# A change to a kernel

A Trainium2 kernel in Tile. Each change is traced through the code before it is run; then its result is given, and at the end why.

## The inputs

From the reference program:

~~~python
D_MODEL = 1024
BATCH = 1
SEQ = 256
DEPTH = 2
D_FF = 2816
CHUNK = 128
A_GROUPS = 4
A_GROUP_CH = 128
A_HALF = A_GROUPS * A_GROUP_CH
N_HEADS = 8
HEAD_DIM = 64
ATT_W = N_HEADS * HEAD_DIM
IDX_HEADS = 8
IDX_DIM = 64
TOPK_MAX = 256
Q_BLOCK = 128
ROPE_THETA = 10000.0
EPS = 1e-6
SPLIT_SIZES = (A_HALF, A_HALF, ATT_W, ATT_W, ATT_W, IDX_HEADS * IDX_DIM, IDX_DIM, IDX_HEADS, D_MODEL, D_MODEL)
SPLIT_POINTS = tuple(int(v) for v in np.cumsum(SPLIT_SIZES)[:-1])
N_IN = int(sum(SPLIT_SIZES))
N_HEADS_2 = 4
BRANCH_WIDTH = N_HEADS_2 * HEAD_DIM
N_BRANCHES = 4
RMS_EPS = 1e-6
DSW_PATTERNS = ((128, 1), (512, 4), (2048, 16))
MLA_Q_RANK = 192
MLA_KV_RANK = 128
MLA_NOPE_DIM = 64
MLA_ROPE_DIM = 32
MLA_V_DIM = 64
NSA_CMP_BLOCK = 32
NSA_CMP_STRIDE = 16
NSA_CMP_HIDDEN = 128
NSA_SEL_BLOCK = 64
NSA_TOP_N = 16
NSA_WINDOW = 512
NSA_KV_DIM = 64
NSA_FORCE_SCORE = 1e9
N_ALIBI_HEADS = 8
D_IN = sum(w for _, w in IN_SPLITS)
_drawn_inputs = setup_inputs
def setup_inputs(seed=0):
    out = dict(first_inputs(seed))
    for name, value in second_inputs(seed + 1).items():
        if name != "x":
            out[name + "_2"] = value
    return out
def setup_inputs(seed=0):
    import zlib
    import numpy as np
    out = dict(_drawn_inputs(seed))
    spreads = {}
    factors = {'b_gate': 7.769,
     'gmlp_ln_g': 4.687,
     'gmlp_ln_b': 8.0,
     'mla_q_norm_2': 8.0,
     'mla_kv_norm_2': 7.045,
     'nsa_pos_2': 4.08,
     'nsa_b1_2': 8.0,
     'nsa_b2_2': 8.0,
     'b_merge_2': 8.0}
    for name, (base, spread) in spreads.items():
        noise = np.random.default_rng([zlib.crc32(name.encode()), seed]).standard_normal(out[name].shape)
        drawn = base * np.exp(spread * noise) if base else spread * noise
        out[name] = __import__('jax').numpy.asarray(drawn.astype(out[name].dtype))
    for name, factor in factors.items():
        out[name] = (out[name] * factor).astype(out[name].dtype)
    return out
~~~

## The kernel

This version passes the check below. Parts that the changes do not touch are left out, as marked.

~~~python
import math
from contextlib import ExitStack
import numpy as np
import concourse.bass as bass
import concourse.tile as tile
from concourse import mybir
F32 = mybir.dt.float32
F32R = mybir.dt.float32r
BF16 = mybir.dt.bfloat16
AF = mybir.ActivationFunctionType
ALU = mybir.AluOpType
AX = mybir.AxisListType
D = 1024
T = 256
P = 128
DFF = 2816
DEPTH = 2
EPS = 1e-6
NEG = -1e30
PICKED = -2e38
CH = 2048
R = np.arange
def _tiles(k):
    return [(a, min(P, k - a)) for a in range(0, k, P)]
def _block_chunks(out, key, name, idx, rows, cols):
    per = CH // len(cols)
    if per >= len(rows) > 4:
        per = 4
# ... lines 29 to 55 left out
def _plan():
    out = []
    k8 = _tiles(D)
    def ffn(s, l):
        for b in range(11):
            cols = np.concatenate([b * 256 + R(256), DFF + b * 256 + R(256)])
            _block_chunks(out, (s, l, "gu", b), f"ffn{s}_w_gu", (l,), k8, cols)
        for cb in range(2):
# ... lines 64 to 66 left out
        for n, cols in L1_BLOCKS:
            _block_chunks(out, ("m", l, n), "w_in", (l,), k8, cols)
        for cb in range(2):
            _block_chunks(out, ("m", l, "pa", cb), "w_pa", (l,), _tiles(512), cb * 512 + R(512))
            _block_chunks(out, ("m", l, "pb", cb), "w_pb", (l,), _tiles(512), cb * 512 + R(512))
        for cb in range(2):
# ... lines 73 to 75 left out
        for n, cols in L2_BLOCKS:
# ... lines 77 to 84 left out
        for cb in range(2):
            _block_chunks(out, ("s", l, "out", cb), "w_out_2", (l,), k8, cb * 512 + R(512))
    return out
PLAN = _plan()
def _pack_weights(inputs):
    flat = np.empty(sum(P * len(rows) * len(cols) for _, _, _, rows, cols in PLAN), np.float32)
    at = 0
    for _, name, idx, rows, cols in PLAN:
# ... lines 93 to 108 left out
def _tables():
# ... lines 110 to 114 left out
    mult = (dist <= 128) * 1 + (dist % 4 == 0) * 1 + (dist % 16 == 0) * 1
# ... lines 116 to 119 left out
    t = R(T).reshape(2, P).T
    dc = t[:, :, None] - (R(15) * 16 + 31)[None, None, :]
    tcmp = np.stack([np.where(dc >= 0, -float(c) * dc, NEG) for c in sc], axis=2)
    strict = np.zeros((P, 384))
    strict[:, :P] = np.where(i[:, None] < i[None, :], 0.0, NEG)
    strict[:, 256:] = strict[:, :P]
# ... lines 126 to 132 stand in the diff
    n = -(-v.shape[-1] // P)
    if n * P != v.shape[-1]:
        v = np.concatenate([v, np.zeros(n * P - v.shape[-1], v.dtype)])
    return v.reshape(n, P).T
def _pack_cols(inp):
    parts = []
    for l in range(DEPTH):
        for n in ("ffn1_norm", "mix_norm", "ffn2_norm", "norm_g_2", "mla_q_norm_2", "mla_kv_norm_2"):
            parts.append((f"{n}{l}", _cols(inp[n][l])))
        parts.append((f"bs{l}", inp["gmlp_b_s"][l].T))
        parts.append((f"b1{l}", inp["nsa_b1_2"][l].T))
        parts.append((f"b2k{l}", np.concatenate([inp["nsa_b2_2"][l, 0]] * 2)[:, None]))
        pos = inp["nsa_pos_2"][l].reshape(2, 16, P)
        parts.append((f"pos{l}", np.concatenate([pos[0].T, pos[1].T], axis=1)))
        w2 = inp["nsa_w2_2"][l]
# ... lines 148 to 154 stand in the diff
    def __getitem__(self, k):
        return self.tiles[k // 2][:, k % 2]
class K:
    def __init__(self, nc, tc, ctx, t, cols_at, tabs_at, stop):
        self.nc, self.tc, self.t, self.stop = nc, tc, t, stop
        self.cols_at, self.tabs_at = cols_at, tabs_at
        pool = lambda n, b, **k: ctx.enter_context(tc.tile_pool(name=n, bufs=b, **k))
        self.const = pool("const", 1)
        self.w = pool("w", 4)
        self.s = pool("s", 2)
        self.big = pool("big", 1)
# ... lines 166 to 168 left out
        at = 0
        for i, (key, _, _, rows, cols) in enumerate(PLAN):
# ... lines 171 to 173 left out
        self.ready = {}
        self.n = 0
    def acc(self):
        self.n += 1
        return self.psA.tile([P, 512], F32, tag="acc", name=f"acc{self.n}")
    def misc(self):
        self.n += 1
        return self.psB.tile([P, 512], F32, tag="misc", name=f"misc{self.n}")
# ... lines 182 to 190 stand in the diff
    def col(self, name):
        a, n = self.cols_at[name]
        return self.cols[:, a:a + n]
    def tab(self, name):
# ... lines 195 to 201 stand in the diff
        i = self.next_chunk
        if i >= len(PLAN):
            return
        self.next_chunk += 1
        key, _, _, rows, cols = PLAN[i]
        n = len(rows) * len(cols)
# ... lines 208 to 223 stand in the diff
        while self.next_chunk <= min(i + self.AHEAD, len(PLAN) - 1):
            self.emit_chunk()
        return self.ready.pop(key)
    def chunks(self, key):
        c = 0
        while key + (c,) in self.pos:
            yield c, PLAN[self.pos[key + (c,)][0]]
            c += 1
    def gemm(self, key, xh, xl):
        nc = self.nc
        plan = list(self.chunks(key))
        nk = sum(len(p[3]) for _, p in plan)
        N = len(plan[0][1][4])
# ... lines 237 to 249 stand in the diff
        nc = self.nc
        m = len(parts[0])
# ... lines 252 to 258 stand in the diff
        tmp = self.tl([P, 2], "rt", 2)
        if m == 2:
            nc.gpsimd.tensor_tensor(tmp, ss[:, 0], ss[:, 1], op=ALU.add)
        else:
            tmp = ss[:, 0]
        ms = self.tl([P, 2], "rm", 2)
# ... lines 265 to 281 stand in the diff
                g = gain[:, j + kk:j + kk + 1]
                nc.scalar.activation(xh[:, kk], v[:, kk], AF.Copy, scale=g)
                nc.vector.scalar_tensor_tensor(xl[:, kk], v[:, kk], g, xh[:, kk].bitcast(F32),
                                               op0=ALU.mult, op1=ALU.subtract)
        else:
            nc.scalar.activation(xh, v, AF.Copy, scale=scale)
            nc.vector.scalar_tensor_tensor(xl, v, scale, xh.bitcast(F32), op0=ALU.mult, op1=ALU.subtract)
        return xh, xl
    def heads_t(self, src, n=4, rows=P, scales=(1.0, 1.0)):
        nc = self.nc
        out = []
        for j in range(0, n, 2):
            tp = self.misc()
# ... lines 295 to 314 stand in the diff
                    nc.vector.tensor_tensor(y, ps[t], x[t][cb], op=ALU.add)
                new[t][cb] = y
        return new
    def softmax_pv(self, t, nh, score, bias, scale, v, y_of):
        nc = self.nc
        nk = P * (t + 1)
        mx = self.tl([P, nh], f"mx{nh}", 3)
        sums = self.tl([P, nh], f"sm{nh}", 4)
        order = [h for g in range(0, nh, 4) for h in (g, g + 2, g + 1, g + 3)]
        sb = {}
        for j in range(0, nh, 2):
            ps = self.misc().rearrange("p (h k) -> p h k", h=2)
# ... lines 327 to 333 stand in the diff
                                               scale=-scale, scalar=3e38, accum_out=mx[:, h:h + 1])
        for h in order:
            nc.scalar.activation(sb[h], sb[h], AF.Exp, bias=mx[:, h:h + 1], scale=-1.0, accum_out=sums[:, h:h + 1])
        blocks = [(h, kt) for h in order for kt in range(t + 1)]
        for b0 in range(0, len(blocks), 4):
            tp = self.misc()
# ... lines 340 to 346 stand in the diff
        rs = self.tl([P, nh], f"rs{nh}", 4)
        nc.vector.reciprocal(rs, sums)
        return rs
    def rope(self, dst, src, r, table, t, nh, d):
        nc = self.nc
        half = d // 2
        tb = table.rearrange("p (t c) -> p t c", t=2)[:, t]
# ... lines 354 to 361 stand in the diff
        return a, b
    def ffn(self, x, s, l):
        nc = self.nc
        xh, xl = self.norm_t(x, self.col(f"ffn{s}_norm{l}"))
        r = self.rrms(x, D)
        ah, al = Pairs([]), Pairs([])
        for b in range(11):
            ps = self.gemm((s, l, "gu", b), xh, xl)
            a = []
            for t in range(2):
                sg = self.t1("sg")
# ... lines 373 to 376 left out
            h, lo = self.split_pair(lambda k, t: a[t][:, (k % 2) * P:(k % 2 + 1) * P], None, 2 * b)
# ... lines 378 to 380 left out
    def mixer1(self, x, l):
        nc = self.nc
        xh, xl = self.norm_t(x, self.col(f"mix_norm{l}"))
        r = self.rrms(x, D)
        rt = lambda t: r[:, t:t + 1]
        big = self.big
# ... lines 387 to 398 stand in the diff
        for t in range(2):
            a, b = self.rope(None, ps[t].rearrange("p (h d) -> p h d", d=64), rt(t), rope64, t, 5, 64)
            nc.vector.tensor_add(qi[t][:, 0:4], a[:, 0:4], b[:, 0:4])
            nc.vector.tensor_add(ki[t], a[:, 4:5].to_broadcast([P, 2, 64]), b[:, 4:5].to_broadcast([P, 2, 64]))
        ps = self.gemm(("m", l, "qib"), xh, xl)
# ... lines 404 to 415 left out
        bias = []
        for t in range(2):
            nk = P * (t + 1)
            cz = causal[:, (1 - t) * P:]
            sc = None
            for j0, s in ((0, 0), (0, 1), (2, 0), (2, 1)):
                ps2 = self.misc().rearrange("p (s k) -> p s k", s=2)[:, :, :nk]
                sl = slice(s * 64, (s + 1) * 64)
# ... lines 424 to 430 stand in the diff
                    new = self.t1("sc")
                    nc.vector.scalar_tensor_tensor(new[:, :nk], rl[:, j, :nk], wi[:, t, h:h + 1],
                                                   cz if sc is None else sc, op0=ALU.mult, op1=ALU.add)
                    sc = new[:, :nk]
            for _ in range(8):
                m8 = self.tl([P, 8], "m8", 2)
# ... lines 437 to 441 left out
            nc.vector.tensor_scalar(drop[:, :nk], sc, 0.5 * PICKED, NEG, op0=ALU.is_gt, op1=ALU.mult)
            bt = self.t1("bias")
            nc.vector.tensor_add(bt[:, :nk], drop[:, :nk], cz)
            bias.append(bt[:, :nk])
        def roped(name):
            ps = self.gemm(("m", l, name), xh, xl)
# ... lines 448 to 454 stand in the diff
        q = roped("q")
        qt = self.heads_t(lambda j, t: q[t][:, 2 * j:2 * j + 2])
        k = roped("k")
        kt_ = self.heads_t(lambda j, t: k[t][:, 2 * j:2 * j + 2])
        u, va, v = [], [], []
# ... lines 460 to 466 stand in the diff
        for t in range(2):
            st = self.tl([P, 6], "bn", 2)
            nc.vector.bn_stats(st, va[t])
            mv = self.tl([P, 2], "mv", 2)
            nc.vector.bn_aggr(mv, st)
            ve = self.tl([P, 1], "ve", 2)
# ... lines 473 to 488 stand in the diff
                                               op0=ALU.add, op1=ALU.mult)
            ya.append(y)
        yb = []
        for t in range(2):
            yps = self.misc()
            def score(h, o, t=t):
                s = slice(64 * (h % 2), 64 * (h % 2) + 64)
                nc.tensor.matmul(o, qt[h // 2][s, t * P:(t + 1) * P], kt_[h // 2][s, :P * (t + 1)],
                                 start=True, stop=True)
# ... lines 498 to 518 stand in the diff
        for cb in range(2):
# ... lines 520 to 538 stand in the diff
    def mixer2(self, x, l, first):
        nc = self.nc
        big = self.big
        if first:
            g = self.tl([P, 8], "fg", 1)
            nc.vector.tensor_mul(g, self.col("norm_g_2" + str(l)), self.col("final_norm"))
            xh, xl = self.norm_t(x, g)
            r1 = self.rrms(x, D)
            fn = [self.bcast_row(self.t["final_norm"][c * 512:(c + 1) * 512], 512, "fn") for c in range(2)]
# ... lines 548 to 554 stand in the diff
            r2 = self.rrms(x, D)
            r = self.tl([P, 2], "r12", 1)
            nc.gpsimd.tensor_tensor(r, r1, r2, op=ALU.mult)
        else:
            xh, xl = self.norm_t(x, self.col("norm_g_2" + str(l)))
            r = self.rrms(x, D)
# ... lines 561 to 576 stand in the diff
            src = ps[t][:, 364:492].rearrange("p (c d) -> p c d", c=2)
            nc.scalar.activation(z, src[:, :, None, :].to_broadcast([P, 2, 2, 64]), AF.Copy, scale=rt(t))
            kv2.append(z)
        rq = self.rrms([[p0[t][:, :192]] for t in range(2)], 192)
        rkv = self.rrms([[p0[t][:, 192:320]] for t in range(2)], 128)
        tq = self.misc()
        for t in range(2):
            nc.tensor.transpose(tq[:, t * P:(t + 1) * P], p0[t][:, 0:128], self.ident)
        for t in range(2):
            nc.tensor.transpose(tq[:64, T + t * P:T + (t + 1) * P], p0[t][:, 128:192], self.ident)
        tk = self.misc()
# ... lines 588 to 594 stand in the diff
        nc.scalar.activation(ckt, tk[:, :T], AF.Copy, scale=kg[:, 0:1])
        bq, bk, bv = [], [], []
        rope32 = self.tab("rope32")
        for t in range(2):
            sl = slice(t * P, (t + 1) * P)
            pq = self.misc()[:, :384]
            nc.tensor.matmul(pq, cqt[:, 0, sl], uq[0], start=True, stop=False)
# ... lines 602 to 614 stand in the diff
            nc.vector.tensor_add(y[:, :, 64:], a.to_broadcast([P, 4, 32]), b.to_broadcast([P, 4, 32]))
            bk.append(y)
            y = self.t1("bv")
            nc.scalar.activation(y, pk[:, 256:], AF.Copy, scale=rkv[:, t:t + 1])
            bv.append(y)
        bqt = self.heads_t(lambda j, t: bq[t][:, j], rows=96)
        bkt = self.heads_t(lambda j, t: bk[t][:, j], rows=96)
# ... lines 622 to 626 left out
        hid = self.tl([P, 2, 16], "hid", 1)
        hps = self.misc()
        for c in range(2):
            blk = self.t1("blk", (P, 16, 15))
            for par in range(2):
                s = slice(par * 64, par * 64 + 64)
# ... lines 633 to 639 stand in the diff
                                 start=(q == 0), stop=(q == 15))
        for c in range(2):
            nc.vector.tensor_scalar(hid[:, c, :15], hps[:, c * 16:c * 16 + 15], self.col(f"b1{l}")[:, c:c + 1], None,
                                    op0=ALU.add)
        h15 = hid[:, :, :15]
        t1 = self.tl([P, 2, 15], "ge1", 1)
        nc.vector.tensor_mul(t1, h15, h15)
        t2 = self.tl([P, 2, 15], "ge2", 1)
        nc.vector.tensor_scalar(t2, t1, 0.044715, 1.0, op0=ALU.mult, op1=ALU.add)
# ... lines 649 to 651 left out
        nc.scalar.activation(t4, t3, AF.Tanh, scale=math.sqrt(2.0 / math.pi))
# ... lines 653 to 662 left out
        kct = self.tl([P, 15], "kct", 1)
        nc.vector.tensor_scalar(kct, cps[:, 0:15], self.col(f"b2k{l}")[:, 0:1], None, op0=ALU.add)
        for h in range(4):
            s = slice(32 * h, 32 * h + 32)
            nc.vector.tensor_tensor(self.vblk[s, h * 64:(h + 1) * 64], cps[s, 64:128], b2v[s], op=ALU.add)
# ... lines 668 to 674 stand in the diff
            nc.scalar.activation(z[:, 0], ps[t][:, 448:512], AF.Copy, scale=rt(t))
            nc.scalar.activation(z[:, 1], ps[t][:, 384:448], AF.Copy, scale=rt(t))
            ksd.append(z)
        cqk = self.heads_t(lambda j, t: ksd[t] if j == 3 else p1[t][:, (0, 128, 384)[j]:(128, 256, 512)[j]])
        def qk_t(name, qscale):
# ... lines 680 to 686 stand in the diff
        sg = {}
# ... lines 688 to 703 stand in the diff
        def plain(i, score, bias, scale, v):
            out = []
            for t in range(2):
                yps = self.misc()
                rs = self.softmax_pv(t, 4, lambda h, o, t=t: score(h, o, t),
                                     lambda h, t=t: bias(h)[:, (1 - t) * P:], scale, v,
                                     lambda h, yps=yps: yps[:, h * 64:(h + 1) * 64])
# ... lines 711 to 723 left out
        tcmp = self.tab("tcmp").rearrange("p (t h n) -> p t h n", t=2, h=4)
        yc = []
        for t in range(2):
            tsl = slice(t * P, (t + 1) * P)
            gc = self.tl([P, 4, 3], "gc", 2)
            gth = self.tl([P, 12], "gct", 2)
# ... lines 730 to 732 left out
            for s in range(2):
                sps = self.misc()
                sl = slice(64 * s, 64 * s + 64)
# ... lines 736 to 759 left out
            parts = [(oc, rc)]
            for b in range(2):
                yps = self.misc()
# ... lines 763 to 766 left out
                rs = self.softmax_pv(t, 4, score, lambda h, t=t: tcc[:, h, (1 - t) * P:], 0.125,
                                     lambda h, kt, b=b: p1[kt][:, 256 + b * 64:320 + b * 64],
                                     lambda h, yps=yps: yps[:, h * 64:(h + 1) * 64])
# ... lines 770 to 783 left out
            nc.vector.tensor_mul(y, total, sg[2, t])
            yc.append(y)
        finish(2, yc)
        aqk = qk_t("aqk", 1.0)
# ... lines 788 to 833 stand in the diff
        mh, ml = Pairs([]), Pairs([])
        m = [[None, None], [None, None]]
        for what, i in MERGE_ORDER:
            for cb in range(2):
                if what == "m":
# ... lines 839 to 862 stand in the diff
    def run(self):
        nc, t = self.nc, self.t
        x = [[None, None], [None, None]]
# ... lines 866 to 879 stand in the diff
        self.negones = self.const.tile([P, P], F32, name="negones")
        nc.gpsimd.memset(self.negones, -1.0)
# ... lines 882 to 888 stand in the diff
        nc.gpsimd.memset(self.vblk, 0.0)
        self.pcmp = []
        for i in range(2):
            y = self.const.tile([P, 4, 32], F32, name=f"pcmp{i}")
            nc.gpsimd.memset(y, 0.0)
            self.pcmp.append(y)
# ... lines 895 to 900 left out
        lo, hi = self.stop
        if lo:
            first = [i for i, p in enumerate(PLAN) if p[0][:2] == STEP_KEYS[lo]][0]
            self.next_chunk = first
        for s in steps[lo:hi]:
            x = s(x)
        out = t["out"][0]
        if hi == len(steps):
            r = self.rrms(x, D)
# ... lines 910 to 916 stand in the diff
            for c in range(2):
# ... lines 918 to 920 left out
def build(inputs, stop=(0, 8)):
    import concourse.bacc as bacc
    inp = {n: np.asarray(a) for n, a in inputs.items()}
    tabs, cols = _tables(), _pack_cols(inp)
    tabs_at, cols_at = {}, {}
    for parts, at in ((tabs, tabs_at), (cols, cols_at)):
# ... lines 927 to 930 left out
    w1 = inp["nsa_w1_2"].reshape(DEPTH, 2, 16, P, P).transpose(0, 1, 3, 2, 4).reshape(DEPTH, 2, P, 16 * P)
# ... lines 932 to 954 left out
~~~

## The check

Each version is built for the chip and then run in the instruction-level simulator with its race detector on. The run must end, and the outputs must be finite and agree with the reference within bounds. A version can fail by a data race, a semaphore race, a deadlock, NaN or inf, wrong values, a read of memory that it has not written, or a refusal by the build. The simulator fills memory that was never written with NaN and refuses most reads of bytes that still belong to an earlier tile. Tile gives a tile its slot at its first write; tiles of one tag take their slots in the order in which the code first writes them, while other ready work may be reordered; a deadlock over slots is found when the kernel is built.

## Change 1, to the kernel above

~~~diff
--- before.py
+++ after.py
@@ -126,7 +126,7 @@
     tri = np.where(i[:, None] >= i[None, :], -1.0, 0.0)
     parts = [("ident", np.eye(P)), ("causal", causal), ("rope64", _rope_table(64).reshape(P, -1)),
              ("rope32", _rope_table(32).reshape(P, -1)), ("ta", ta.reshape(P, -1)), ("tc", tc.reshape(P, -1)),
-             ("tcmp", tcmp.reshape(P, -1)), ("strict", strict), ("tri", tri)]
+             ("tcmp", tcmp.reshape(P, -1)), ("tri", tri), ("strict", strict)]
     return [(n, np.ascontiguousarray(a.reshape(P, -1), dtype=np.float32)) for n, a in parts]
 def _cols(v):
     v = np.asarray(v)
@@ -148,7 +148,10 @@
         parts.append((f"w2{l}", np.concatenate([w2[0], w2[0], w2[1]], axis=1)))
     parts.append(("final_norm", _cols(inp["final_norm"])))
     return parts
-N2, N1 = 38, 12
+STORE = {"x": 6, "xt": 8, "m": 11, "e": 11, "g": 11, "a": 7, "mg": 4}
+N1 = 14
+SPLIT = 1024
+NRAW, NSPLIT = 3, 3
 class Pairs:
     def __init__(self, tiles):
         self.tiles = tiles
@@ -182,9 +185,9 @@
     def tl(self, shape, tag, bufs=2, dt=F32, pool=None):
         self.n += 1
         return (pool or self.s).tile(shape, dt, tag=tag, name=f"{tag}_{self.n}", bufs=bufs)
-    def t2(self, name, shape=(P, 512), dt=F32):
+    def t2(self, name, role, shape=(P, 512), dt=F32):
         self.n += 1
-        return self.big.tile(list(shape), dt, tag="t2", name=f"{name}_{self.n}", bufs=N2)
+        return self.big.tile(list(shape), dt, tag=role, name=f"{name}_{self.n}", bufs=STORE[role])
     def t1(self, name, shape=(P, 256), dt=F32):
         self.n += 1
         return self.big.tile(list(shape), dt, tag="t1", name=f"{name}_{self.n}", bufs=N1)
@@ -195,7 +198,7 @@
         a, n = self.tabs_at[name]
         return self.tabs[:, a:a + n]
     def bcast_row(self, src, n, name):
-        x = self.t2(name, (P, n))
+        x = self.t2(name, "e", (P, n))
         self.nc.gpsimd.dma_start(x, bass.AP(tensor=src.tensor, offset=src.offset, ap=[[0, P], [1, n]]))
         return x
     def emit_chunk(self):
@@ -208,16 +211,23 @@
         at = self.pos[key][1]
         nc = self.nc
         with self.tc.high_priority():
-            raw = self.w.tile([P, CH], F32, tag="raw", name=f"raw{i}", bufs=4)
+            raw = self.w.tile([P, CH], F32, tag="raw", name=f"raw{i}", bufs=NRAW)
             src = self.t["weights"]
             nc.sync.dma_start(raw[:, :n], bass.AP(tensor=src.tensor, offset=src.offset + at, ap=[[n, P], [1, n]]))
-            hi = self.w.tile([P, CH], F32R, tag="hi", name=f"hi{i}", bufs=4)
-            lo = self.w.tile([P, CH], F32R, tag="lo", name=f"lo{i}", bufs=4)
-            nc.scalar.activation(hi[:, :n], raw[:, :n], AF.Copy)
-            nc.vector.tensor_sub(lo[:, :n], raw[:, :n], hi[:, :n].bitcast(F32))
-        shape = dict(k=len(rows))
-        self.ready[key] = (hi[:, :n].rearrange("p (k c) -> p k c", **shape),
-                           lo[:, :n].rearrange("p (k c) -> p k c", **shape))
+            per = max(1, SPLIT // len(cols))
+            parts = []
+            for k0 in range(0, len(rows), per):
+                k1 = min(k0 + per, len(rows))
+                m = (k1 - k0) * len(cols)
+                x = raw[:, k0 * len(cols):k1 * len(cols)]
+                hi = self.w.tile([P, SPLIT], F32R, tag="hi", name=f"hi{i}_{k0}", bufs=NSPLIT)
+                lo = self.w.tile([P, SPLIT], F32R, tag="lo", name=f"lo{i}_{k0}", bufs=NSPLIT)
+                nc.scalar.activation(hi[:, :m], x, AF.Copy)
+                nc.vector.tensor_sub(lo[:, :m], x, hi[:, :m].bitcast(F32))
+                for k in range(k1 - k0):
+                    sl = slice(k * len(cols), (k + 1) * len(cols))
+                    parts.append((hi[:, sl], lo[:, sl]))
+        self.ready[key] = parts
     AHEAD = 3
     def take(self, key):
         i = self.pos[key][0]
@@ -237,13 +247,12 @@
         ps = [self.acc()[:, :N] for _ in range(2)]
         k = 0
         for c, (_, _, _, rows, _) in plan:
-            hi, lo = self.take(key + (c,))
-            for j in range(len(rows)):
+            for hi, lo in self.take(key + (c,)):
                 for t in range(2):
                     sl = slice(t * P, (t + 1) * P)
-                    nc.tensor.matmul(ps[t], xh[k][:, sl], hi[:, j], start=(k == 0), stop=False)
-                    nc.tensor.matmul(ps[t], xh[k][:, sl], lo[:, j], start=False, stop=False)
-                    nc.tensor.matmul(ps[t], xl[k][:, sl], hi[:, j], start=False, stop=(k == nk - 1))
+                    nc.tensor.matmul(ps[t], xh[k][:, sl], hi, start=(k == 0), stop=False)
+                    nc.tensor.matmul(ps[t], xh[k][:, sl], lo, start=False, stop=False)
+                    nc.tensor.matmul(ps[t], xl[k][:, sl], hi, start=False, stop=(k == nk - 1))
                 k += 1
         return ps
     def rrms(self, parts, width, mult=None):
@@ -252,7 +261,7 @@
         ss = self.tl([P, m, 2], "ss", 2)
         for c in range(m):
             for t in range(2):
-                junk = self.t2("junk")
+                junk = self.t2("junk", "a")
                 x = parts[t][c]
                 nc.scalar.activation(junk[:, :x.shape[-1]], x, AF.Square, accum_out=ss[:, c, t:t + 1])
         r = self.tl([P, 2], "r", 3)
@@ -265,17 +274,17 @@
         nc.gpsimd.tensor_scalar(ms, tmp, 1.0 / width, EPS, op0=ALU.mult, op1=ALU.add)
         nc.gpsimd.tensor_tensor(r, ms, self.neghalf, op=ALU.pow)
         return r
-    def split_t(self, src, gain, nk, scale=1.0):
-        hl = [self.split_pair(src, gain, j, scale) for j in range(0, nk, 2)]
+    def split_t(self, src, gain, nk, scale=1.0, role="m"):
+        hl = [self.split_pair(src, gain, j, scale, role) for j in range(0, nk, 2)]
         return Pairs([h for h, _ in hl]), Pairs([l for _, l in hl])
-    def split_pair(self, src, gain, j, scale=1.0):
+    def split_pair(self, src, gain, j, scale=1.0, role="m"):
         nc = self.nc
         tp = self.misc()
         for kk in range(2):
             for t in range(2):
                 nc.tensor.transpose(tp[:, kk * T + t * P:kk * T + (t + 1) * P], src(j + kk, t), self.ident)
-        xh = self.t2("xh", (P, 2, T), F32R)
-        xl = self.t2("xl", (P, 2, T), F32R)
+        xh = self.t2("xh", {"n": "m"}.get(role, role), (P, 2, T), F32R)
+        xl = self.t2("xl", {"m": "e", "n": "m"}.get(role, role), (P, 2, T), F32R)
         v = tp.rearrange("p (k t) -> p k t", k=2)
         if gain is not None:
             for kk in range(2):
@@ -295,20 +304,20 @@
             for kk in range(2):
                 for t in range(2):
                     nc.tensor.transpose(tp[:rows, kk * T + t * P:kk * T + (t + 1) * P], src(j + kk, t), self.ident)
-            y = self.t2("ht", (P, 2, T))
+            y = self.t2("ht", "g", (P, 2, T))
             nc.scalar.activation(y[:rows], tp[:rows].rearrange("p (k t) -> p k t", k=2), AF.Copy,
                                  scale=scales[j // 2])
             out.append(y)
         return Pairs(out)
     def norm_t(self, x, gain):
-        return self.split_t(lambda k, t: x[t][k // 4][:, (k % 4) * P:(k % 4 + 1) * P], gain, 8)
+        return self.split_t(lambda k, t: x[t][k // 4][:, (k % 4) * P:(k % 4 + 1) * P], gain, 8, role="xt")
     def residual(self, x, key, xh, xl, half):
         nc = self.nc
         new = [[None, None], [None, None]]
         for cb in range(2):
             ps = self.gemm(key + (cb,), xh, xl)
             for t in range(2):
-                y = self.t2("x")
+                y = self.t2("x", "x")
                 if half:
                     nc.vector.scalar_tensor_tensor(y, ps[t], 0.5, x[t][cb], op0=ALU.mult, op1=ALU.add)
                 else:
@@ -327,7 +336,7 @@
             two = list(enumerate(order[j:j + 2]))
             for n, h in two:
                 score(h, ps[:, n, :nk])
-            y = self.t2("sb", (P, 2, T))
+            y = self.t2("sb", "a", (P, 2, T))
             for n, h in two:
                 sb[h] = y[:, n, :nk]
                 nc.vector.tensor_tensor_reduce(sb[h], ps[:, n, :nk], bias(h), op0=ALU.add, op1=ALU.min,
@@ -340,7 +349,7 @@
             four = blocks[b0:b0 + 4]
             for n, (h, kt) in enumerate(four):
                 nc.tensor.transpose(tp[:, n * P:(n + 1) * P], sb[h][:, kt * P:(kt + 1) * P], self.ident)
-            pt = self.t2("pt")
+            pt = self.t2("pt", "a")
             nc.scalar.activation(pt, tp, AF.Copy)
             for n, (h, kt) in enumerate(four):
                 nc.tensor.matmul(y_of(h), pt[:, n * P:(n + 1) * P], v(h, kt), start=(kt == 0), stop=(kt == t))
@@ -354,8 +363,8 @@
         c = tb[:, None, :d].to_broadcast([P, nh, d])
         s1 = tb[:, None, d:d + half].to_broadcast([P, nh, half])
         s2 = tb[:, None, d + half:].to_broadcast([P, nh, half])
-        a = self.t2("ra", (P, nh, d))
-        b = self.t2("rb", (P, nh, d))
+        a = self.t2("ra", "e", (P, nh, d)) if d == 64 else self.tl([P, nh, d], "ra", 2)
+        b = self.t2("rb", "e", (P, nh, d)) if d == 64 else self.tl([P, nh, d], "rb", 2)
         nc.vector.scalar_tensor_tensor(a, src, r, c, op0=ALU.mult, op1=ALU.mult)
         nc.vector.scalar_tensor_tensor(b[:, :, :half], src[:, :, half:], r, s1, op0=ALU.mult, op1=ALU.mult)
         nc.vector.scalar_tensor_tensor(b[:, :, half:], src[:, :, :half], r, s2, op0=ALU.mult, op1=ALU.mult)
@@ -387,12 +396,12 @@
         rope64 = self.tab("rope64")
         lng = self.bcast_row(self.t["gmlp_ln_g"][l], 512, "lng")
         lnb = self.bcast_row(self.t["gmlp_ln_b"][l], 512, "lnb")
-        wst = self.t2("wst", (P, 4, P))
+        wst = self.t2("wst", "a", (P, 4, P))
         nc.gpsimd.dma_start(wst, self.t["wst"][l])
-        wsm = self.t2("wsm", (P, 4, P))
+        wsm = self.t2("wsm", "a", (P, 4, P))
         nc.gpsimd.affine_select(wsm, wst, pattern=[[0, 4], [1, P]], compare_op=ALU.is_ge, fill=0.0,
                                 base=0, channel_multiplier=-1)
-        qi = [self.t2("qi", (P, 8, 64)) for _ in range(2)]
+        qi = [self.t2("qi", "g", (P, 8, 64)) for _ in range(2)]
         ki = [self.t1("ki", (P, 2, 64)) for _ in range(2)]
         wi = self.tl([P, 2, 8], "wi", 1)
         ps = self.gemm(("m", l, "qia"), xh, xl)
@@ -424,7 +433,7 @@
                 for j in range(2):
                     nc.tensor.matmul(ps2[:, j], qit[j0 + j][sl, t * P:(t + 1) * P], kit[sl, :nk],
                                      start=True, stop=True)
-                rl = self.t2("rl", (P, 2, T))
+                rl = self.t2("rl", "a", (P, 2, T))
                 nc.scalar.activation(rl[:, :, :nk], ps2, AF.Relu)
                 for j in range(2):
                     h = 2 * (j0 + j) + s
@@ -448,7 +457,7 @@
             out = []
             for t in range(2):
                 a, b = self.rope(None, ps[t].rearrange("p (h d) -> p h d", d=64), rt(t), rope64, t, 8, 64)
-                y = self.t2("qr", (P, 8, 64))
+                y = self.t2("qr", "g", (P, 8, 64))
                 nc.vector.tensor_add(y, a, b)
                 out.append(y)
             return out
@@ -460,7 +469,7 @@
         for name, out, f in (("u", u, AF.Gelu_apprx_tanh), ("va", va, AF.Gelu_apprx_tanh), ("v", v, AF.Copy)):
             ps = self.gemm(("m", l, name), xh, xl)
             for t in range(2):
-                y = self.t2(name)
+                y = self.t2(name, "g" if name == "v" else "e")
                 nc.scalar.activation(y, ps[t], f, scale=rt(t))
                 out.append(y)
         ya = []
@@ -473,16 +482,16 @@
             nc.gpsimd.tensor_scalar(ve, mv[:, 1:2], EPS, None, op0=ALU.add)
             rs = self.tl([P, 1], "lr", 2)
             nc.gpsimd.tensor_tensor(rs, ve, self.neghalf[:, :1], op=ALU.pow)
-            vn = self.t2("vn")
+            vn = self.t2("vn", "e")
             nc.vector.tensor_scalar(vn, va[t], mv[:, 0:1], rs, op0=ALU.subtract, op1=ALU.mult)
-            vg = self.t2("vg")
+            vg = self.t2("vg", "e")
             nc.vector.tensor_mul(vg, vn, lng)
-            vb = self.t2("vb")
+            vb = self.t2("vb", "e")
             nc.vector.tensor_add(vb, vg, lnb)
             mx = self.misc()
             for g in range(4):
                 nc.tensor.matmul(mx[:, g * P:(g + 1) * P], wsm[:, g], vb[:, g * P:(g + 1) * P], start=True, stop=True)
-            y = self.t2("ya")
+            y = self.t2("ya", "e")
             for g in range(4):
                 sl = slice(g * P, (g + 1) * P)
                 nc.vector.scalar_tensor_tensor(y[:, sl], mx[:, sl], self.col(f"bs{l}")[:, g:g + 1], u[t][:, sl],
@@ -498,21 +507,21 @@
             rs = self.softmax_pv(t, 8, score, lambda h, t=t: bias[t], 0.125,
                                  lambda h, kt: v[kt][:, h * 64:(h + 1) * 64],
                                  lambda h, yps=yps: yps[:, h * 64:(h + 1) * 64])
-            y = self.t2("yb")
+            y = self.t2("yb", "g")
             nc.vector.tensor_tensor(y.rearrange("p (h d) -> p h d", h=8), yps.rearrange("p (h d) -> p h d", h=8),
                                     rs[:, :, None].to_broadcast([P, 8, 64]), op=ALU.mult)
             yb.append(y)
         cut = lambda y: (lambda j, t: y[t][:, j * P:(j + 1) * P])
-        yah, yal = self.split_t(cut(ya), None, 4)
-        ybh, ybl = self.split_t(cut(yb), None, 4)
+        yah, yal = self.split_t(cut(ya), None, 4, role="n")
+        ybh, ybl = self.split_t(cut(yb), None, 4, role="n")
         th = {}
         for i in (0, 2, 1, 3):
             bg = self.bcast_row(self.t["b_gate"][l, i * 512:(i + 1) * 512], 512, "bg")
             ps = self.gemm(("m", l, f"g{i}"), xh, xl)
             for t in range(2):
-                z = self.t2("gz")
+                z = self.t2("gz", "e")
                 nc.vector.scalar_tensor_tensor(z, ps[t], rt(t), bg, op0=ALU.mult, op1=ALU.add)
-                g = self.t2("g")
+                g = self.t2("g", "e")
                 nc.scalar.activation(g, z, AF.Tanh, scale=0.5)
                 th[i, t] = g
         mh, ml = Pairs([]), Pairs([])
@@ -520,19 +529,18 @@
             pa = self.gemm(("m", l, "pa", cb), yah, yal)
             m = []
             for t in range(2):
-                y = self.t2("mp")
+                y = self.t2("mg", "mg")
                 nc.vector.scalar_tensor_tensor(y, th[cb, t], 1.0, pa[t], op0=ALU.add, op1=ALU.mult)
                 m.append(y)
             pb = self.gemm(("m", l, "pb", cb), ybh, ybl)
             mm = []
             for t in range(2):
-                y = self.t2("mq")
+                y = self.t2("mq", "a")
                 nc.vector.scalar_tensor_tensor(y, th[2 + cb, t], 1.0, pb[t], op0=ALU.add, op1=ALU.mult)
-                z = self.t2("mg")
-                nc.vector.tensor_add(z, m[t], y)
-                mm.append(z)
+                nc.vector.tensor_add(m[t], m[t], y)
+                mm.append(m[t])
             for j in range(0, 4, 2):
-                h, lo = self.split_pair(lambda k, t: mm[t][:, k * P:(k + 1) * P], None, j, 0.5)
+                h, lo = self.split_pair(lambda k, t: mm[t][:, k * P:(k + 1) * P], None, j, 0.5, "n")
                 mh.tiles.append(h)
                 ml.tiles.append(lo)
         return self.residual(x, ("m", l, "out"), mh, ml, False)
@@ -548,7 +556,7 @@
             new = [[None, None], [None, None]]
             for c in range(2):
                 for t in range(2):
-                    y = self.t2("x")
+                    y = self.t2("x", "x")
                     nc.vector.scalar_tensor_tensor(y, x[t][c], r1[:, t:t + 1], fn[c], op0=ALU.mult, op1=ALU.mult)
                     new[t][c] = y
             x = new
@@ -561,16 +569,18 @@
         rt = lambda t: r[:, t:t + 1]
         rh = self.tl([P, 2], "rh", 1)
         nc.vector.tensor_scalar(rh, r, 0.5, None, op0=ALU.mult)
-        uq = [self.t2("uq", (P, 384)) for _ in range(2)]
+        uq = [self.t2("uq", "e", (P, 384)) for _ in range(2)]
         nc.gpsimd.dma_start(uq[0], self.t["uq"][l, 0:P])
         nc.gpsimd.dma_start(uq[1][:64], self.t["uq"][l, P:192])
-        ukv = self.t2("ukv")
+        ukv = self.t2("ukv", "e")
         nc.gpsimd.dma_start(ukv, self.t["ukv"][l])
-        b2v = self.bcast_row(self.t["nsa_b2_2"][l, 1], 64, "b2v")
+        b2v = self.tl([P, 64], "b2v", 1)
+        src = self.t["nsa_b2_2"][l, 1]
+        nc.gpsimd.dma_start(b2v, bass.AP(tensor=src.tensor, offset=src.offset, ap=[[0, P], [1, 64]]))
         ps = self.gemm(("s", l, "p0"), xh, xl)
         p0, kv2 = [], []
         for t in range(2):
-            y = self.t2("p0", (P, 364))
+            y = self.t2("p0", "g", (P, 364))
             nc.scalar.activation(y, ps[t][:, :364], AF.Copy, scale=rt(t))
             p0.append(y)
             z = self.t1("kv2", (P, 2, 2, 64))
@@ -588,7 +598,7 @@
         for t in range(2):
             nc.tensor.transpose(tk[:, t * P:(t + 1) * P], p0[t][:, 192:320], self.ident)
         qg, kg = self.col(f"mla_q_norm_2{l}"), self.col(f"mla_kv_norm_2{l}")
-        cqt = self.t2("cqt", (P, 2, T))
+        cqt = self.t2("cqt", "g", (P, 2, T))
         nc.scalar.activation(cqt[:, 0], tq[:, :T], AF.Copy, scale=qg[:, 0:1])
         nc.scalar.activation(cqt[:64, 1], tq[:64, T:], AF.Copy, scale=qg[:64, 1:2])
         ckt = self.t1("ckt")
@@ -602,13 +612,13 @@
             nc.tensor.matmul(pq, cqt[:64, 1, sl], uq[1][:64], start=False, stop=True)
             pk = self.misc()
             nc.tensor.matmul(pk, ckt[:, sl], ukv, start=True, stop=True)
-            y = self.t2("bq", (P, 4, 96))
+            y = self.t2("bq", "g", (P, 4, 96))
             pq4 = pq.rearrange("p (h d) -> p h d", h=4)
             nc.scalar.activation(y[:, :, :64], pq4[:, :, :64], AF.Copy, scale=rq[:, t:t + 1])
             a, b = self.rope(None, pq4[:, :, 64:], rq[:, t:t + 1], rope32, t, 4, 32)
             nc.vector.tensor_add(y[:, :, 64:], a, b)
             bq.append(y)
-            y = self.t2("bk", (P, 4, 96))
+            y = self.t2("bk", "g", (P, 4, 96))
             nc.scalar.activation(y[:, :, :64], pk[:, :256].rearrange("p (h d) -> p h d", h=4), AF.Copy,
                                  scale=rkv[:, t:t + 1])
             a, b = self.rope(None, p0[t][:, 320:352].rearrange("p (h d) -> p h d", h=1), 1.0, rope32, t, 1, 32)
@@ -633,7 +643,7 @@
                 base = tpc[s, c * T + par:c * T + par + 1]
                 src = bass.AP(tensor=base.tensor, offset=base.offset, ap=[list(base.ap[0]), [2, 16], [16, 15]])
                 nc.vector.tensor_tensor(blk[s], src, pos[s, c, :, None].to_broadcast([64, 16, 15]), op=ALU.add)
-            w1 = self.w.tile([P, CH], F32, tag="raw", name=f"w1_{l}{c}", bufs=4)
+            w1 = self.w.tile([P, CH], F32, tag="raw", name=f"w1_{l}{c}", bufs=NRAW)
             nc.sync.dma_start(w1, self.t["w1"][l, c])
             for q in range(16):
                 nc.tensor.matmul(hps[:, c * 16:c * 16 + 15], w1[:, q * P:(q + 1) * P], blk[:, q],
@@ -668,7 +678,7 @@
         ps = self.gemm(("s", l, "p1"), xh, xl)
         p1, ksd = [], []
         for t in range(2):
-            y = self.t2("p1")
+            y = self.t2("p1", "g")
             nc.scalar.activation(y, ps[t], AF.Copy, scale=rt(t))
             p1.append(y)
             z = self.t1("ksd", (P, 2, 64))
@@ -680,7 +690,7 @@
             ps = self.gemm(("s", l, name), xh, xl)
             rows = []
             for t in range(2):
-                y = self.t2("qk")
+                y = self.t2("qk", "g")
                 nc.scalar.activation(y, ps[t], AF.Copy, scale=rt(t))
                 rows.append(y)
             return self.heads_t(lambda j, t: rows[t][:, j * P:(j + 1) * P], scales=(qscale, 1.0))
@@ -688,16 +698,16 @@
         for n, name in enumerate(("gab", "gcd")):
             ps = self.gemm(("s", l, name), xh, xl)
             for t in range(2):
-                th = self.t2("gth")
+                th = self.t2("gth", "e")
                 nc.scalar.activation(th, ps[t], AF.Tanh, scale=rh[:, t:t + 1])
-                g = self.t2("ggx")
+                g = self.t2("ggx", "e")
                 nc.scalar.activation(g, ps[t], AF.Copy, scale=rt(t))
-                y = self.t2("sg")
+                y = self.t2("sg", "g")
                 nc.vector.scalar_tensor_tensor(y, th, 1.0, g, op0=ALU.add, op1=ALU.mult)
                 sg[2 * n, t], sg[2 * n + 1, t] = y[:, :256], y[:, 256:]
         yt = {}
         def finish(i, y):
-            yt[i] = self.split_t(lambda k, t: y[t][:, k * P:(k + 1) * P], None, 2, 0.5)
+            yt[i] = self.split_t(lambda k, t: y[t][:, k * P:(k + 1) * P], None, 2, 0.5, "n")
         h4 = lambda a: a.rearrange("p (h d) -> p h d", h=4)
         causal = self.tab("causal")
         ta, tcc = h4(self.tab("ta")), h4(self.tab("tc"))
@@ -788,46 +798,47 @@
         ps = self.gemm(("s", l, "adv"), xh, xl)
         adv = []
         for t in range(2):
-            y = self.t2("adv")
+            y = self.t2("adv", "g")
             nc.scalar.activation(y, ps[t], AF.Copy, scale=rt(t))
             adv.append(y)
         plain(0, score_a, lambda h: ta[:, h], 0.125, lambda h, kt: adv[kt][:, h * 64:(h + 1) * 64])
         dqk = qk_t("dqk", 0.125)
-        yps = [self.misc() for _ in range(2)]
-        e = [self.t2("de", (P, 384)) for _ in range(4)]
-        ln = [self.t2("dl", (P, 384)) for _ in range(4)]
-        zs = []
-        for h in range(4):
-            s = slice(64 * (h % 2), 64 * (h % 2) + 64)
-            z = self.acc()[:, :384]
-            kh, qh = dqk[2 + h // 2][s], dqk[h // 2][s]
-            nc.tensor.matmul(z, self.identb, self.strictb, start=True, stop=True, skip_group_check=True)
-            nc.tensor.matmul(z[:, :T], kh[:, :P], qh, start=False, stop=True, skip_group_check=True)
-            nc.tensor.matmul(z[:, T:], kh[:, P:], qh[:, P:], start=False, stop=True, skip_group_check=True)
-            ab = self.t2("dab", (P, 384))
-            nc.scalar.activation(ab, z, AF.Abs)
-            nc.scalar.activation(e[h], ab, AF.Exp, scale=-1.0)
-            zs.append(z)
-        for h in range(4):
-            nc.scalar.activation(ln[h], e[h], AF.Ln, bias=1.0)
-        for h in range(4):
-            z = zs[h]
-            sp = self.t2("dsp", (P, 384))
-            nc.vector.scalar_tensor_tensor(sp, z, 0.0, ln[h], op0=ALU.max, op1=ALU.add)
-            nc.tensor.matmul(z[:, :T], self.tab("tri"), sp[:, :T], start=False, stop=True, skip_group_check=True)
-            nc.tensor.matmul(z[:, P:T], self.negones, sp[:, T:], start=False, stop=True, skip_group_check=True)
-            nc.tensor.matmul(z[:, T:], self.tab("tri"), sp[:, T:], start=False, stop=True, skip_group_check=True)
-            a = self.t2("dat", (P, 384))
-            nc.scalar.activation(a, z, AF.Exp)
-            hs = slice(h * 64, (h + 1) * 64)
-            vs = [adv[kt][:, 256 + h * 64:320 + h * 64] for kt in range(2)]
-            nc.tensor.matmul(yps[0][:, hs], a[:, :P], vs[0], start=True, stop=True)
-            nc.tensor.matmul(yps[1][:, hs], a[:, P:T], vs[0], start=True, stop=False)
-            nc.tensor.matmul(yps[1][:, hs], a[:, T:], vs[1], start=False, stop=True)
+        yps = self.misc().rearrange("p (t c) -> p t c", t=2)
+        tri = self.tab("tri")
+        for h0 in range(0, 4, 2):
+            e, zs = {}, {}
+            for h in (h0, h0 + 1):
+                s = slice(64 * (h % 2), 64 * (h % 2) + 64)
+                z = self.misc()[:, :384]
+                kh, qh = dqk[2 + h // 2][s], dqk[h // 2][s]
+                nc.tensor.matmul(z, self.identb, self.strictb, start=True, stop=True, skip_group_check=True)
+                nc.tensor.matmul(z[:, :T], kh[:, :P], qh, start=False, stop=True, skip_group_check=True)
+                nc.tensor.matmul(z[:, T:], kh[:, P:], qh[:, P:], start=False, stop=True, skip_group_check=True)
+                ab = self.t2("dab", "a", (P, 384))
+                nc.scalar.activation(ab, z, AF.Abs)
+                e[h] = self.t2("de", "a", (P, 384))
+                nc.scalar.activation(e[h], ab, AF.Exp, scale=-1.0)
+                zs[h] = z
+            for h in e:
+                nc.scalar.activation(e[h], e[h], AF.Ln, bias=1.0)
+            for h in e:
+                z = zs[h]
+                sp = self.t2("dsp", "a", (P, 384))
+                nc.vector.scalar_tensor_tensor(sp, z, 0.0, e[h], op0=ALU.max, op1=ALU.add)
+                nc.tensor.matmul(z[:, :T], tri, sp[:, :T], start=False, stop=True, skip_group_check=True)
+                nc.tensor.matmul(z[:, P:T], self.negones, sp[:, T:], start=False, stop=True, skip_group_check=True)
+                nc.tensor.matmul(z[:, T:], tri, sp[:, T:], start=False, stop=True, skip_group_check=True)
+                a = self.t2("dat", "a", (P, 384))
+                nc.scalar.activation(a, z, AF.Exp)
+                hs = slice(h * 64, (h + 1) * 64)
+                vs = [adv[kt][:, 256 + h * 64:320 + h * 64] for kt in range(2)]
+                nc.tensor.matmul(yps[:, 0, hs], a[:, :P], vs[0], start=True, stop=True)
+                nc.tensor.matmul(yps[:, 1, hs], a[:, P:T], vs[0], start=True, stop=False)
+                nc.tensor.matmul(yps[:, 1, hs], a[:, T:], vs[1], start=False, stop=True)
         yd = []
         for t in range(2):
             y = self.t1("y3")
-            nc.vector.tensor_tensor(y, yps[t][:, :256], sg[3, t], op=ALU.mult)
+            nc.vector.tensor_tensor(y, yps[:, t], sg[3, t], op=ALU.mult)
             yd.append(y)
         finish(3, yd)
         th = {}
@@ -839,24 +850,24 @@
                     bm = self.bcast_row(self.t["b_merge_2"][l, i, cb * 512:(cb + 1) * 512], 512, "bg")
                     ps = self.gemm(("s", l, "merge", i, cb), xh, xl)
                     for t in range(2):
-                        z = self.t2("gz")
+                        z = self.t2("gz", "e")
                         nc.vector.scalar_tensor_tensor(z, ps[t], rt(t), bm, op0=ALU.mult, op1=ALU.add)
-                        g = self.t2("th")
+                        g = self.t2("th", "e")
                         nc.scalar.activation(g, z, AF.Tanh, scale=0.5)
                         th[i, cb, t] = g
                     continue
                 ps = self.gemm(("s", l, "branch", i, cb), *yt[i])
                 for t in range(2):
-                    y = self.t2("mp")
+                    fresh = m[cb][t] is None
+                    y = self.t2("mg", "mg") if fresh else self.t2("mp", "a")
                     nc.vector.scalar_tensor_tensor(y, th[i, cb, t], 1.0, ps[t], op0=ALU.add, op1=ALU.mult)
-                    if m[cb][t] is not None:
-                        z = self.t2("mg")
-                        nc.vector.tensor_add(z, m[cb][t], y)
-                        y = z
-                    m[cb][t] = y
+                    if fresh:
+                        m[cb][t] = y
+                    else:
+                        nc.vector.tensor_add(m[cb][t], m[cb][t], y)
                 if i == BRANCH_ORDER[-1]:
                     for j in range(0, 4, 2):
-                        h, lo = self.split_pair(lambda k, t: m[cb][t][:, k * P:(k + 1) * P], None, j, 0.5)
+                        h, lo = self.split_pair(lambda k, t: m[cb][t][:, k * P:(k + 1) * P], None, j, 0.5, "n")
                         mh.tiles.append(h)
                         ml.tiles.append(lo)
         return self.residual(x, ("s", l, "out"), mh, ml, False)
@@ -866,14 +877,17 @@
         xin = t["x"][0]
         for c in range(2):
             for i in range(2):
-                y = self.t2("x")
+                y = self.t2("x", "x")
                 nc.scalar.dma_start(y, xin[i * P:(i + 1) * P, c * 512:(c + 1) * 512])
                 x[i][c] = y
-        self.tabs = self.const.tile([P, t["tabs"].shape[1]], F32, name="tabs")
+        nt = t["tabs"].shape[1] - 384
+        self.tabs = self.const.tile([P, nt], F32, name="tabs")
         nc.gpsimd.dma_start(self.tabs[:, :P], t["tabs"][:, :P])
         self.cols = self.const.tile([P, t["cols"].shape[1]], F32, name="cols")
         nc.scalar.dma_start(self.cols, t["cols"])
-        nc.gpsimd.dma_start(self.tabs[:, P:], t["tabs"][:, P:])
+        nc.gpsimd.dma_start(self.tabs[:, P:], t["tabs"][:, P:nt])
+        strict = self.t2("strict", "a", (P, 384))
+        nc.gpsimd.dma_start(strict, t["tabs"][:, nt:])
         self.ident = self.tabs[:, :P]
         self.neghalf = self.const.tile([P, 2], F32, name="neghalf")
         nc.gpsimd.memset(self.neghalf, -0.5)
@@ -882,7 +896,7 @@
         self.identb = self.const.tile([P, P], BF16, name="identb")
         nc.vector.tensor_copy(self.identb, self.ident)
         self.strictb = self.const.tile([P, 384], BF16, name="strictb")
-        nc.vector.tensor_copy(self.strictb, self.tab("strict"))
+        nc.vector.tensor_copy(self.strictb, strict)
         self.hidv = self.const.tile([P, 4, 32], F32, name="hidv")
         nc.gpsimd.memset(self.hidv, 0.0)
         self.vblk = self.const.tile([P, 256], F32, name="vblk")
@@ -910,7 +924,7 @@
             for c in range(2):
                 fn = self.bcast_row(t["final_norm_g_2"][c * 512:(c + 1) * 512], 512, "fn")
                 for i in range(2):
-                    y = self.t2("oo")
+                    y = self.t2("oo", "e")
                     nc.vector.scalar_tensor_tensor(y, x[i][c], r[:, i:i + 1], fn, op0=ALU.mult, op1=ALU.mult)
                     nc.sync.dma_start(out[i * P:(i + 1) * P, c * 512:(c + 1) * 512], y)
         else:
~~~

### Trace

1. The diff, in order.
- `_tables`: `strict` moves last.
- `N2 = 38` gives way to `STORE` (x 6, xt 8, m 11, e 11, g 11, a 7, mg 4). `N1` goes 12 to 14, `NRAW` and `NSPLIT` are 3.
- `t2` takes a role as its tag; every call is given one.
- `emit_chunk`: raw 4 to 3 slots; hi/lo become `[P, 1024]`, several per chunk. `gemm` walks the list `parts`.
- `split_pair`: roles "xt", "m" (xl in "e") and "n" (both in "m").
- `rope` with d=32 uses tags `ra`/`rb`, bufs 2. `b2v` gets its own tag.
- mixer1 and mixer2 merges: `mg` tiles with in-place adds.
- `w1` takes `bufs=NRAW`.
- D attention: heads in pairs, `z` moves from `acc` to `misc`, one `yps` bank, Ln in place.
- `run`: `tabs` shrinks by 384 columns, `strict` goes to an "a" tile.

2. Tables. `strict` is 384 wide and last, so `nt` is its offset. `dma_start(strict, t["tabs"][:, nt:])` writes it before `tensor_copy(self.strictb, strict)`. `tri` now ends at `nt`, inside `self.tabs`.

3. Space per partition. Old: t2 38×2 = 76 KiB, t1 12, pool w 12×8 = 96, total 184. New: 58×2 = 116, t1 14, raw 24, hi/lo 6×4 = 24, total 178. `ra`, `rb` and `b2v` add about 2.3 KiB; `tabs` drops 1.5. The total shrinks.

4. `emit_chunk` with 512 columns and 4 rows: `per` = 2, k0 = 0 and 2, m = 1024, `x` = raw[0:1024] and raw[1024:2048]. `parts` holds 4 entries, so `k` advances as before. The `hi` slots follow write order and are freed by matmuls in that order. They starve only if a matmul needs a later chunk.

5. Does `w1` in "raw" starve under `AHEAD = 3`? At `take(p0, 1)` = chunk i, chunks up to i+3 are emitted. These are the 2 chunks of p1 and the first of gab, taking the printed use order (`L2_BLOCKS` is left out). `w1` is written after them in the tag.
- A raw tile is freed once all its `lo` parts are written. Once p0 is consumed, the three hi slots hold (i+1,0), (i+1,2) and (i+2,0).
- Raw i+1 is freed. Raw i+2 and i+3 stay held until the p1 gemm, which the code places after the `hps` matmuls.
- One slot is left: `w1` c=0 takes it, 16 matmuls free it, and c=1 takes it. The count fits with no slot to spare.

6. FFN. "xt" holds 8 tiles, and `norm_t` makes 4 xh + 4 xl. The next set waits only on the previous gemms. Line 377 calls `split_pair` with the default role, so 11 xh go to "m" (11) and 11 xl to "e" (11), an exact fit. Lines 373 to 376 are left out; any "e" tile there is unseen.

7. Tag "x", 6 slots, with 4 old tiles live in `residual`.
- cb=0 writes 2 new tiles into the free slots. These adds read x[t][0], whose other readers (`norm_t`, `rrms`) are earlier, so 2 slots return for cb=1.
- The `first` branch of mixer2 runs c then t in the same way.
- No wait points forward.

8. mixer1, tag "e". `lng` and `lnb` live until `vg` and `vb` of t=1. The `ra`/`rb` tiles die at their adds.
- Then u0, u1, va0 and va1 make 6.
- t=0: `vn` 7, va0 dies; `vg`, `vb` and `ya` peak near 8. t=1 is similar.
- Gates, order (0, 2, 1, 3): all 8 `g` tiles stay until the pa/pb stage. At i=3, t=1 the live set is at most 7 g + `bg` + `gz` + new g = 10.
- ya0 and ya1 die in `split_t`, which does not depend on the gates. 10 ≤ 11.

9. mixer1, tag "m". yah, yal, ybh and ybl are 2 tiles each, 8 in all, read by pa/pb for both cb.
- cb=0 then writes four more, in order: xh(j=0) 9, xl 10, xh(j=2) 11, xl 12. The twelfth has no slot until a ya tile is released.
- That release needs all of `gemm(pa, 1)`, which stands later in the code. Does that gemm depend on the twelfth write?
- Its weights follow pb 0 in the hi order, and pb 0 is consumed. Its `acc` tiles need pa 0 or pb 0 read, and `mg`/`mq` do that before the split. It uses no `misc` tile.
- The data graph has no cycle, so the gemm can run first if ready work is reordered past the pending write. The 4 transposes of j=2 write `tp`, which needs only a `misc` bank.
- After pa 1, four slots return. cb=1 needs 4 more: 4 yb + 4 + 4 = 12, but yb dies in pb 1, before the split.
- This step closes only through reordering.

10. mixer1, other tags. "mg" holds 2 tiles per cb, 4 in all. "g" at attention: qt 2, kt 2, v 2, yb 2, with q and k rows dead after `heads_t`. In "a", `wsm` dies at the gmlp matmuls. `softmax_pv` with nh=8 holds 4 `sb` plus rotating `pt`, at most 7.

11. mixer2, tag "g".
- p0 2, cqt 1, bq/bk 4, bqt/bkt 4 total 11. cqt, bq and bk die early.
- p0 columns 352:364 look like gate inputs, read in left-out lines 730 to 732.
- If so, the live set at `sg` is p0 2, bqt/bkt 4, p1 2, cqk 2 = 10, and four `sg` tiles bring it to 14.
- Branch B needs sg[1,t], a half of gab's tiles. The write for t=0 takes slot 11. The write for t=1 then needs a release.
- bqt/bkt are read by score matmuls for both t. Those for t=1 need a `yps` and `ps` from `misc` and `sb` tiles in "a", none of which depends on sg t=1. `yps` for t=0 can be freed as well.
- On the printed lines, B's scores can free 4 slots, giving 6 + 4 = 10. Where `plain(1, …)` stands, lines 711 to 723, is left out.
- `aqk` later needs 2 rows + 2 heads, once p0, p1, cqk and gab's tiles are partly dead: gab stays for branch A, gcd for D, so 4 + 4 + `adv` 2 = 10.

12. mixer2, tag "m". Four `finish` calls give 8 tiles. The split at the last branch adds 4 per cb, after three branches' yt tiles have met both cb, if the printed `for cb` inner loop holds. Live: 2 + 8 = 10. "mg": m[cb][t] is 4 tiles in 4 slots. The in-place `tensor_add` has identical source and destination patterns.

13. D attention. `yps` and two `z` are live together, needing 3 `misc` slots. `yps` is first written after both z. The psB size is left out (lines 166 to 168). The old code held 2 `yps`, and `yps` plus `ps` in softmax.
- With 2 slots, the `yps` write waits for z0 to be released at Exp. Pair 2 would then need z2 and z3: z3 waits for z2, whose release at Exp needs `dsp` of head 2, which tag "a" takes only after `dab` of head 3, and that one reads z3. That is a cycle, so in that case it would deadlock.

14. Shared `yps` bank. The Trainium skill, PSUM — Partial Sum Buffer, states that a `start` matmul clears the bits of the whole bank, not the data.
- Per head: t0 start; t1 start sets the bits of its own columns; t1 accumulates at once. No other start falls between the last two on this tile.
- Finished columns keep their data. All 512 columns are written by h=3.
- `z` accumulates in its own bank after the full-width `strictb` write. "a" holds at most ab, e×2, sp and a.

15. Weighing. No value, bank or unwritten-read fault shows. The risk is a slot deadlock at build: the twelfth "m" tile (step 9), the 14 "g" tiles (step 11) and the single free raw slot (step 5). Each has an acyclic order on the printed lines. The riskiest is the twelfth "m" write, closed by `pa = self.gemm(("m", l, "pa", cb), yah, yal)` for cb=1 needing nothing from it. A pass is forecast narrowly, with deadlock the alternative.

Verdict before the run: it passes the check (chance of passing: 50 in 100).

### Result

The version passed the check.

## Why change 1 passed

A near version deadlocked:

~~~text
DeadlockException: Deadlock detected!
Tile mg_1492_11337 (needed by I-11338, InstTensorTensor from kernel.py::866) is waiting for a slot of tag 'mg' of pool 'big' (bufs=4); all of that tag's slots are held by mg_1466_11129, mg_1468_11133, mg_1472_11161, mg_1474_11165.
Tile mp_1517_11453 (needed by I-11454, InstTensorScalarPtr from kernel.py::863) is waiting for a slot of tag 'a' of pool 'big' (bufs=7); all of that tag's slots are held by mp_1491_11335, mp_1493_11339, mp_1497_11367, mp_1499_11371, mp_1503_11399, mp_1505_11403, mp_1515_11449.
[cut]
~~~

From that version to this one:

~~~diff
--- before.py
+++ after.py
@@ -530,5 +530,5 @@
             m = []
             for t in range(2):
-                y = self.t2("mp", "a")
+                y = self.t2("mg", "mg")
                 nc.vector.scalar_tensor_tensor(y, th[cb, t], 1.0, pa[t], op0=ALU.add, op1=ALU.mult)
                 m.append(y)
@@ -538,7 +538,6 @@
                 y = self.t2("mq", "a")
                 nc.vector.scalar_tensor_tensor(y, th[2 + cb, t], 1.0, pb[t], op0=ALU.add, op1=ALU.mult)
-                z = self.t2("mg", "mg")
-                nc.vector.tensor_add(z, m[t], y)
-                mm.append(z)
+                nc.vector.tensor_add(m[t], m[t], y)
+                mm.append(m[t])
             for j in range(0, 4, 2):
                 h, lo = self.split_pair(lambda k, t: mm[t][:, k * P:(k + 1) * P], None, j, 0.5, "n")
@@ -860,11 +859,11 @@
                 ps = self.gemm(("s", l, "branch", i, cb), *yt[i])
                 for t in range(2):
-                    y = self.t2("mp", "a")
+                    fresh = m[cb][t] is None
+                    y = self.t2("mg", "mg") if fresh else self.t2("mp", "a")
                     nc.vector.scalar_tensor_tensor(y, th[i, cb, t], 1.0, ps[t], op0=ALU.add, op1=ALU.mult)
-                    if m[cb][t] is not None:
-                        z = self.t2("mg", "mg")
-                        nc.vector.tensor_add(z, m[cb][t], y)
-                        y = z
-                    m[cb][t] = y
+                    if fresh:
+                        m[cb][t] = y
+                    else:
+                        nc.vector.tensor_add(m[cb][t], m[cb][t], y)
                 if i == BRANCH_ORDER[-1]:
                     for j in range(0, 4, 2):
~~~

The place that separates the two versions is tag "mg" with `STORE` value 4. In mixer2, `m[cb][t]` holds four running sums (2 cb × 2 t). The change takes one "mg" tile per sum (`self.t2("mg", "mg") if fresh`) and adds later branches in place with `nc.vector.tensor_add(m[cb][t], m[cb][t], y)`, so no fifth tile is requested.

The near version wrote `z = self.t2("mg", "mg")` and `tensor_add(z, m[cb][t], y)` for every branch after the first. The rule comes from the code and the message: a tile needs a free slot at its first write, and a slot returns only after the tile's last use. After the second branch, four sums fill the tag: mg_1466, mg_1468, mg_1472 and mg_1474. The third branch's add, I-11338, needs a slot for mg_1492. Its own input is likely mg_1466, and the other three are freed only by adds whose outputs come later in the tag. The wait on tag 'a' likely follows from this: seven `mp` tiles sit unread behind the stalled adds. Tile found the cycle at build, so no program resulted.

The kernel before the change had the same out-of-place add, protected by the 38 shared slots of `N2`. The printed part of the message names only mixer2's tiles; mixer1's rewrite alone is not run.

On a chip. No chip run of this version is shown, and a pass in the simulator leaves that open.

The trace in hindsight. The forecast was right. Step 12 decided it in one line: "4 tiles in 4 slots", with the in-place add. Step 15 omitted "mg", where the near version deadlocked.

Step 12, "Live: 2 + 8 = 10", is false. After the cb=0 split, the last branch's two `yt` tiles and four `mh`/`ml` tiles are live. Those two die in the cb=1 gemm, before the cb=1 split brings `mh`/`ml` to eight. With role "n" and nk=2, each `finish` gives 2 tiles, so the peak is 8, against 11. Step 9, "That release needs all of `gemm(pa, 1)`", is also false: `Pairs` maps k = 0 and 1 to the first `yah` and `yal` tiles, so they are released halfway through that gemm.

Steps 5, 6, 11 and 13 rested on left-out lines. The pass settles those doubts and step 9's twelfth "m" tile.

To carry over. When one large tag is split into small per-role tags, count the running accumulators in each. An add that writes a new tile of a tag while reading an old one needs a slot beyond the live sums, unless it is done in place.
